# A change to a kernel

A Trainium2 kernel in Tile for eight cores. Each change is traced through the code before it is run; then its result is given, and at the end why.

## The inputs

From the reference program:

~~~python
D_MODEL = 1024
BATCH = 1
SEQ = 2048
DEPTH = 1
HY_WIDTH = 512
HY_GROUPS = 8
HY_ORDER = 2
HY_EMB = 33
HY_BANDS = (HY_EMB - 1) // 2
HY_FILT_HIDDEN = 64
HY_FAST_DECAY = 0.3
HY_SLOW_DECAY = 1.5
HY_DECAY_TARGET = 1e-2
HY_MAX_DECAY = math.log(HY_DECAY_TARGET) / HY_FAST_DECAY
HY_MIN_DECAY = math.log(HY_DECAY_TARGET) / HY_SLOW_DECAY
HY_COLS = 3 * HY_WIDTH
RW_WIDTH = 512
RW_HEAD = 64
RW_HEADS = RW_WIDTH // RW_HEAD
RW_LORA_W = 64
RW_LORA_A = 64
RW_LORA_G = 128
RW_GN_EPS = 64e-5
RW_SIZES = [RW_WIDTH, RW_WIDTH, RW_WIDTH, RW_LORA_W, RW_LORA_W, RW_LORA_A, RW_LORA_A, RW_LORA_G]
RW_OFFSETS = [sum(RW_SIZES[:i + 1]) for i in range(len(RW_SIZES) - 1)]
RW_COLS = sum(RW_SIZES)
GATE_COLS = 2 * D_MODEL
IN_COLS = HY_COLS + RW_COLS + GATE_COLS
FFN_HIDDEN = ((8 * D_MODEL + 3 * 256 - 1) // (3 * 256)) * 256
DN_ALPHA = (2.0 * DEPTH) ** 0.25
DN_BETA = (8.0 * DEPTH) ** -0.25
LN_EPS = 1e-5
kernel_name = "hyena_rwkv7_gated_hybrid_encoder_layer"
~~~

The reference program's inputs, by name, type and shape, before any split over the cores:

~~~text
x: bfloat16 [1, 2048, 1024]
w_in: bfloat16 [1, 1024, 5504]
hy_conv_w: bfloat16 [1, 3, 1536]
hy_conv_b: bfloat16 [1, 1536]
hy_filt_w1: bfloat16 [1, 33, 64]
hy_filt_b1: bfloat16 [1, 64]
hy_filt_w2: bfloat16 [1, 64, 64]
hy_filt_b2: bfloat16 [1, 64]
hy_filt_w3: bfloat16 [1, 64, 64]
hy_filt_b3: bfloat16 [1, 64]
hy_filt_w4: bfloat16 [1, 64, 2048]
hy_sin_freq: bfloat16 [1, 3, 64]
hy_skip: bfloat16 [1, 2, 512]
rw_mu: bfloat16 [1, 1920]
rw_w0: bfloat16 [1, 2, 512]
rw_w2: bfloat16 [1, 2, 64, 512]
rw_a0: bfloat16 [1, 2, 512]
rw_a2: bfloat16 [1, 2, 64, 512]
rw_g2: bfloat16 [1, 128, 512]
rw_k_k: bfloat16 [1, 512]
rw_k_a: bfloat16 [1, 512]
rw_r_k: bfloat16 [1, 8, 64]
rw_gn_w: bfloat16 [1, 512]
rw_gn_b: bfloat16 [1, 512]
w_hy_out: bfloat16 [1, 512, 1024]
w_rw_out: bfloat16 [1, 512, 1024]
w_o: bfloat16 [1, 1024, 1024]
ln1_w: bfloat16 [1, 1024]
ln1_b: bfloat16 [1, 1024]
ffn_w_gate: bfloat16 [1, 1024, 2816]
ffn_w_up: bfloat16 [1, 1024, 2816]
ffn_w_down: bfloat16 [1, 2816, 1024]
ln2_w: bfloat16 [1, 1024]
ln2_b: bfloat16 [1, 1024]
~~~

## The kernel

This version passes the check below. Parts that the changes do not touch are left out, as marked.

~~~python
import math
import ml_dtypes
import numpy as np
import concourse.bass as bass
from concourse import mybir
from concourse.kernels.custom_comms.mesh import (
    tile_mesh_allgather_device,
    tile_mesh_alltoall_device,
)
F32 = mybir.dt.float32
BF = mybir.dt.bfloat16
ACTF = mybir.ActivationFunctionType
ALU = mybir.AluOpType
AX = mybir.AxisListType
L = 2048
D = 1024
FF = 2816
ALPHA = 2.0 ** 0.25
KAPPA = math.exp(-0.5)
ALLC = ("core_a", "core_b", "hbm")
DBG = None
bf = ml_dtypes.bfloat16
def input_shard_spec():
    return {
        "rw_w0": (None, None, ALLC),
        "rw_w2": (None, None, None, ALLC),
        "rw_a0": (None, None, ALLC),
        "rw_a2": (None, None, None, ALLC),
        "rw_g2": (None, None, ALLC),
        "rw_k_k": (None, ALLC),
        "rw_k_a": (None, ALLC),
        "rw_r_k": (None, ALLC, None),
        "rw_gn_w": (None, ALLC),
        "rw_gn_b": (None, ALLC),
        "hy_skip": (None, None, ALLC),
    }
def _consts():
    c = {}
    n1 = np.arange(16)[:, None]
    q = np.arange(32)
    k1q = np.where(q <= 16, q, q - 16)
    ang = 2 * np.pi * n1 * k1q[None] / 32
    f1 = np.where(q[None] <= 16, np.cos(ang), -np.sin(ang))
    F1 = np.zeros((128, 256))
    for cc in range(8):
        F1[cc * 16:(cc + 1) * 16, cc * 32:(cc + 1) * 32] = f1
    c["F1"] = F1.astype(bf)
    wgt = np.where((k1q == 0) | (k1q == 16), 1.0, 2.0) / 4096
    f3 = (np.where(q[None] <= 16, np.cos(ang), -np.sin(ang)) * wgt[None]).T
    F3 = np.zeros((128, 2, 128))
    for half in range(2):
        for cc in range(4):
            F3[cc * 32:(cc + 1) * 32, half, (half * 4 + cc) * 16:(half * 4 + cc + 1) * 16] = f3
    c["F3"] = F3.reshape(128, 256).astype(bf)
    n2 = np.arange(128)[:, None, None]
    k1 = np.arange(17)[None, :, None]
    k2 = np.arange(128)[None, None, :]
    th = 2 * np.pi * ((n2 * k1 + 32 * n2 * k2) % 4096) / 4096
    c["FW"] = np.stack([np.cos(th), -np.sin(th), np.sin(th)], axis=2).reshape(128, -1).astype(bf)
    thT = th.transpose(2, 1, 0)
    c["IW"] = np.stack([np.cos(thT), np.sin(thT), -np.sin(thT)], axis=2).reshape(128, -1).astype(bf)
    t = np.linspace(0.0, 1.0, L, dtype=np.float32)
    w = (2.0 * math.pi * np.arange(L, dtype=np.float32) / L).astype(np.float32)
    f = np.linspace(1e-4, 15, 16, dtype=np.float32)
    a = (w[:, None] * f[None]).astype(np.float32)
    feats = np.concatenate([t[:, None], np.cos(a), -np.sin(a)], axis=1).T
    ft = np.concatenate([feats[:, :1024], feats[:, 1024:]], axis=0).astype(np.float32)
    c["feat"] = ft
    mx, mn = math.log(1e-2) / 0.3, math.log(1e-2) / 1.5
    dl = np.abs(np.linspace(mn, mx, 512, dtype=np.float32))
    c["win"] = np.exp(-t[None] * dl[:, None]).astype(bf)
    p = np.arange(128)
    pd, pt = p // 64, p % 64
    same = pd[:, None] == pd[None]
    fwdrow = pd[:, None] == 0
    s, tt = pt[:, None], pt[None]
    strictT = same & np.where(fwdrow, s < tt, s > tt)
    colt = np.arange(64)[None]
    inclT = np.where(fwdrow, s <= colt, s >= colt)
    half = lambda a: np.concatenate([a[:64, :64], a[64:, 64:]], axis=0)
    c["mB"] = np.concatenate([-1.0 * half(strictT), 1.0 * inclT], axis=1).astype(bf)
    lv = []
    for l in range(6):
        m = 1 << l
        blk = (pt[:, None] // (2 * m)) == (pt[None] // (2 * m))
        off = np.where(fwdrow, (s // m) > (tt // m), (s // m) < (tt // m))
        lv.append((same & blk & off) * 1.0 + np.eye(128))
    lv.append(lv[0].T)
    c["mL"] = np.concatenate([half(m) for m in lv], axis=1).astype(bf)
    eye = np.eye(128)
    c["I4"] = np.asarray(eye).astype(bf)
    c["Ic"] = np.tile(half(np.asarray(eye)), (1, 4)).astype(bf)
    sel = np.zeros((128, 64))
    sel[64:] = np.eye(64)
    c["sel"] = sel.astype(bf)
    c["okn"] = np.stack([p < 64, p >= 64], axis=1).astype(bf)
    sm = np.ones((128, 520), np.float32)
    sm[:, ::65] = 0
    c["sm"] = sm.astype(bf)
    eg = np.ones((8, 2), np.float32)
    eg[0, 0] = 0
    eg[7, 1] = 0
    c["eg"] = eg
    pm = np.zeros((8, 128), np.float32)
    pm[0::2, :64] = 1
    pm[1::2, 64:] = 1
    c["pm"] = pm
    sg = np.where(p < 64, 1.0, -1.0)
    pc = np.zeros((128, 8), np.float32)
    pc[:, 0] = np.where(p < 64, 0.0, -1.0)
    pc[:, 1] = np.where(p < 64, -1.0, 0.0)
    pc[:, 2] = -KAPPA * sg
    pc[:, 3] = KAPPA * sg
    c["pc"] = pc
    return c
def kernel(tc, ins, outs):
    nc = tc.nc
    out = outs[0]
    pid = nc.partition_id()
    RG = [list(range(8))]
    CN = {k: nc.inline_tensor(np.ascontiguousarray(v), name="cst_" + k) for k, v in _consts().items()}
    def dump(name, ap):
        if DBG is not None:
            DBG(nc, name, ap)
    load = {"A": 0.0, "D": 0.0}
    def busy(a=0.0, d=0.0):
        load["A"] += a
        load["D"] += d
        top = max(load["A"], load["D"]) - 2.5
        load["A"] = max(load["A"], top)
        load["D"] = max(load["D"], top)
    def cp(o, i, n=512):
        ca, cd = n / 1200 + 0.06, n / 960 + 0.07
        if load["A"] + ca <= load["D"] + cd:
            busy(a=ca)
            nc.scalar.copy(o, i)
        else:
            busy(d=cd)
            nc.vector.tensor_copy(o, i)
    def cpb(o, i, b, n=512):
        ca, cd = n / 1200 + 0.06, n / 960 + 0.07
        if load["A"] + ca <= load["D"] + cd:
            busy(a=ca)
            nc.scalar.activation(o, i, ACTF.Identity, bias=b)
        else:
            busy(d=cd)
            nc.vector.tensor_scalar(o, i, b, None, ALU.add)
    def drive(*gens):
        live = [[e[0], e[1], e[2] if len(e) > 2 else 0.0] for e in gens]
        while live:
            it = min(live, key=lambda x: x[2] / x[1])
            try:
                c = next(it[0])
                it[2] += c or 1.0
                yield c
            except StopIteration:
                live.remove(it)
    def pool(name, side="left"):
        return tc.sbuf_pool(name=name, bufs=1, side=side, reuse_waits="tile")
    cmPs = tc.psum_pool(name="ps", bufs=8)
    psp = cmPs.__enter__()
    cmDr = tc.tile_pool(name="dr", bufs=1, space=bass.MemoryType.DRAM)
    dr = cmDr.__enter__()
    def ps(dt=F32):
        return psp.tile([128, 512 if dt == F32 else 1024], dt, tag="b", name="psb")
    hyS = dr.tile([192, L], BF, name="hyS")
    fS = dr.tile([256, L], BF, name="fS")
    hyA = dr.tile([8, 64, 256], BF, name="hyA")
    hyR = dr.tile([8, 64, 256], BF, name="hyR")
    rwA = dr.tile([8, 64, 256], BF, name="rwA")
    rwR = dr.tile([8, 64, 256], BF, name="rwR")
    oA = dr.tile([2, 128, D], BF, name="oA")
    def const(name, dt=BF, pool=None, q=None):
        a = CN[name]
        t = pool.tile(list(a.shape), dt, name="c_" + name)
        (q or nc.sync).dma_start(out=t[:], in_=a[:, :])
        return t
    cmP = pool("pers")
    pers = cmP.__enter__()
    cmM = pool("mix", "right")
    mp = cmM.__enter__()
    cmH = pool("hyc")
    hy = cmH.__enter__()
    I4 = const("I4", pool=pers)
    ID = I4[:, 0:128]
    mhalf = pers.tile([128, 16], F32, name="mhalf")
    nc.vector.memset(mhalf[:], -0.5)
    xTo = pers.tile([128, 8, 258], BF, name="xTo")
    w_in = ins["w_in"][0, :, :].rearrange("(k p) c -> p k c", p=128)
    kxa = mp.tile([128, L], BF, name="kxa")
    rda = mp.tile([128, L], BF, name="rda")
    cvc = mp.tile([128, L], BF, name="cvc")
    LA = mp.tile([128, 8, 768], BF, name="LA")
    LAv = LA[:].rearrange("p s (j t) -> p s j t", j=3)
    LAc = LA[:].rearrange("p s (j c t) -> p s j c t", j=3, c=4)
    FW = hy.tile([128, 17 * 384], BF, name="FW")
    IW = hy.tile([128, 17 * 384], BF, name="IW")
    FWv = FW[:].rearrange("p (a b c) -> p a b c", a=17, b=3)
    IWv = IW[:].rearrange("p (a b c) -> p a b c", a=17, b=3)
    F1 = hy.tile([128, 256], BF, name="F1")
    F3 = hy.tile([128, 256], BF, name="F3")
    F3v = F3[:].rearrange("p (a b) -> p a b", a=2)
    H = [hy.tile([128, 17, 2, 64], BF, name=f"H{o}") for o in range(2)]
    zP = [hy.tile([128, 8, 128], BF, name=f"zP{j}") for j in range(3)]
    cmR = pool("proj", "right")
    pp = cmR.__enter__()
    um = [pp.tile([128, L], BF, name=f"um{mt}") for mt in range(3)]
    a0 = [pp.tile([128, L + 2], BF, name=f"a0{mt}") for mt in range(3)]
    a2 = [pp.tile([128, L + 2], BF, name=f"a2{mt}") for mt in range(3)]
    wp = pp.tile([128, 8, 384], BF, name="wp")
    wl_ = mp.tile([128, 3120], BF, name="wl", tag="pre0", bufs=1)
    wl = wl_[:, 0:3072].rearrange("p (k c) -> p k c", k=8)
    xo_ = mp.tile([128, 2080], BF, name="xo", tag="pre1", bufs=1)
    xo = xo_[:, 0:2048].rearrange("p (a d) -> p a d", a=2)
    xh = pp.tile([2, D], BF, name="xh")
# ... lines 216 to 220 left out
    cr = pp.tile([4, 3, 64], BF, name="cr")
    mr = pp.tile([1, 12, 64], BF, name="mr")
# ... lines 223 to 226 left out
    wst = pp.tile([64, 3, 64], BF, name="wst")
    nc.vector.memset(wst[:, 0, :], 0.0)
    gq.dma_start(out=wst[0:33, 0, :], in_=ins["hy_filt_w1"][0, :, :])
    edge = pp.tile([128, 2], F32, name="edge")
# ... lines 231 to 237 left out
    cf = pp.tile([128, 6, 4], F32, name="cf")
    dg3 = pp.tile([128, 3, 3, 128], BF, name="dg3")
# ... lines 240 to 259 left out
    def cps(o, i, c):
        if load["A"] + 0.48 <= load["D"] + 0.6:
            busy(a=0.48)
            nc.scalar.activation(o, i, ACTF.Copy, scale=c)
        else:
            busy(d=0.6)
            nc.vector.tensor_scalar(o, i, c, None, ALU.mult)
    xmine = [pp.tile([128, 8, 128], BF, name=f"xmine{i}") for i in range(2)]
    xTa = [pp.tile([128, 8, 8, 128], BF, name=f"xTa{i}") for i in range(2)]
    def conv(g, mts):
        a = g * 512
        for mt in mts:
# ... lines 272 to 279 left out
            if mt < 2:
                dst = (kxa, rda)[mt]
                nc.vector.tensor_copy(dst[0:64, a:a + 512], cv[64:128])
                busy(d=0.2)
                d3 = dst[64:128, :].rearrange("p (c t) -> p c t", t=64)
                nc.gpsimd.tensor_copy(d3[:, 24 - 8 * g:32 - 8 * g, :], cv[64:128].rearrange("p (c t) -> p c t", t=64)[:, ::-1, :])
            nc.sync.dma_start(out=hyS[(0, 2, 1)[mt] * 64:(0, 2, 1)[mt] * 64 + 64, a:a + 512], in_=cv[0:64])
            yield 0.2
    def ldP(t, src):
        nc.sync.dma_start(out=t[:], in_=src.flatten().rearrange("(g p m) -> p g m", g=8, p=128))
    def lora():
        pt = ps(BF)
# ... lines 292 to 294 left out
        mine = pp.tile([128, 3, 256], BF, name="mine")
        uls = []
        for j in range(3):
# ... lines 298 to 300 left out
            ul = pp.tile([128, 258], BF, name="ul", tag="ul", bufs=3)
# ... lines 302 to 304 left out
        one = pp.tile([128, 1], F32, name="one")
# ... lines 306 to 308 left out
        for j in range(3):
# ... lines 310 to 316 left out
            else:
                tl = pp.tile([128, 256], BF, name="tl")
                nc.scalar.activation(tl[:], pt[:, 0:256], ACTF.Tanh, scale=0.5)
                nc.vector.tensor_scalar(mine[:, 2, :], tl[:], 0.5, 0.5, ALU.mult, ALU.add)
        tile_mesh_allgather_device(tc, LA[:], mine[:].rearrange("p j t -> p (j t)"), "R p f -> S p R f", replica_groups=RG, stream="la")
    def proj():
        for (i, rh) in ((0, 0), (1, 0), (0, 1), (1, 1)):
            for mt in range(3):
# ... lines 325 to 329 left out
                u = pp.tile([128, 512], BF, name="u", tag="u", bufs=3)
# ... lines 331 to 343 left out
            if (i, rh) == (1, 0):
                yield from conv(0, (0, 1, 2))
            if (i, rh) == (0, 1):
                yield from conv(1, (0, 1, 2))
        yield from conv(3, (0, 1))
        yield from conv(2, (0, 1))
        yield from conv(3, (2,))
        yield from conv(2, (2,))
    cmF = pool("filt")
    fp = cmF.__enter__()
    pq = []
    feat = fp.tile([128, 1024], F32, name="feat")
    nc.vector.memset(feat[:], 0.0)
    w4r = fp.tile([64, 4, 64], BF, name="w4r")
    par = fp.tile([8, 2, 64], BF, name="fpar")
    win = fp.tile([128, L], BF, name="win")
    w4s = fp.tile([128, 4, 64], BF, name="w4s")
    wf = fp.tile([128, 3, 128], F32, name="wf")
# ... lines 362 to 371 left out
    w2l = mp.tile([128, 2, 64], BF, name="w2l")
    gq.dma_start(out=w2l[:, 0, :], in_=ins["rw_w2"][0, :, :, :].rearrange("d k c -> (d k) c"))
    gq.dma_start(out=w2l[:, 1, :], in_=ins["rw_a2"][0, :, :, :].rearrange("d k c -> (d k) c"))
    prr = mp.tile([5, 2, 64], BF, name="prr")
# ... lines 376 to 392 left out
    g2 = mp.tile([128, 64], BF, name="g2")
    gq.dma_start(out=g2[:], in_=ins["rw_g2"][0, :, :])
    gnw = mp.tile([128, 2, 64], BF, name="gnw")
    gq.dma_start(out=gnw[:, 0, :], in_=ins["rw_gn_w"][0:1, :].partition_broadcast(128))
    gq.dma_start(out=gnw[:, 1, :], in_=ins["rw_gn_b"][0:1, :].partition_broadcast(128))
    parm = mp.tile([128, 1], F32, name="parm")
# ... lines 399 to 407 left out
    def bcast(i):
        tile_mesh_allgather_device(tc, xTa[i][:].rearrange("p r k t -> p r (k t)"), xmine[i][:].rearrange("p k t -> p (k t)"), "R p f -> S p R f", replica_groups=RG, stream=f"x{i}")
    bcast(0)
    nc.gpsimd.dma_start(out=w4r[:], in_=ins["hy_filt_w4"][0, :, :].rearrange("k (a c) -> k a c", a=4)[:, :, bass.ds(pid * 64, 64)])
    lora()
    def filt():
# ... lines 414 to 421 left out
        pf = fp.tile([128, 8], F32, name="pf")
        nc.vector.tensor_copy(pf[:], pt[:, 0:8])
        sc = fp.tile([128, 3], F32, name="sc")
        nc.vector.tensor_scalar(sc[:], pf[:, 3:6], 1.0 / (2 * math.pi), None, ALU.mult)
        sb = fp.tile([128, 3], F32, name="sb")
# ... lines 427 to 432 left out
        W4 = fp.tile([128, 2, 2, 128], BF, name="W4")
# ... lines 434 to 440 left out
        MAGIC = 1.5 * 2.0 ** 23
        for j in range(3):
            hn = []
            for b in range(2):
# ... lines 445 to 447 left out
                yv = fp.tile([128, 512], F32, name="yv", tag="yv", bufs=2)
                nc.scalar.activation(yv[:], pt[:], ACTF.Identity, scale=sc[:, j:j + 1], bias=sb[:, j:j + 1])
                nv = fp.tile([128, 512], F32, name="nv", tag="nv", bufs=2)
# ... lines 451 to 454 left out
                hc = fp.tile([128, 512], F32 if j < 2 else BF, name=f"hc{min(j, 1)}{b}", tag=f"hc{j // 2}{b}", bufs=1)
# ... lines 456 to 460 left out
        for o in range(2):
            for h in range(2):
                fch = fp.tile([128, 1024], BF, name="fch", tag="fch", bufs=2)
# ... lines 464 to 478 left out
            yield 1
        yield from early(hcur[1])
    def filth():
        for o in range(2):
            Af = fb.tile([128, 17, 4, 64], BF, name="Af")
# ... lines 484 to 507 left out
    def ldfw():
        yield 1
        for (t, tv, nm) in ((FW, FWv, "FW"), (IW, IWv, "IW")):
            nc.sync.dma_start(out=t[:], in_=CN[nm][:, :])
            yield 1
    w2s = mp.tile([128, 2, 2, 128], BF, name="w2s")
    pr = mp.tile([128, 8], F32, name="pr")
    rkw = mp.tile([128, 2], BF, name="rkw")
    p0 = mp.tile([128, 3120], BF, name="p0", tag="pre0", bufs=1)
    p1 = mp.tile([128, 2080], BF, name="p1", tag="pre1", bufs=1)
    c65 = lambda a: a.rearrange("p (c t) -> p c t", t=65)
    sg65 = c65(p0[:, 0:1040].bitcast(F32))
    EP, EN = c65(p0[:, 1040:1560]), c65(p0[:, 1560:2080])
# ... lines 521 to 526 left out
    def lor(pt, j, g):
        gb = 3 - g
        rev = LAc[:, 2 * gb:2 * gb + 2, j][:, ::-1, ::-1, :]
        nc.tensor.matmul(pt[:], w2s[:, 0, j, :], LAv[:, 2 * g:2 * g + 2, j, :], start=True, stop=False)
        nc.tensor.matmul(pt[:], w2s[:, 1, j, :], rev, start=False, stop=True)
    tots = mp.tile([128, 32], F32, name="tots")
    def feat_a(g):
# ... lines 534 to 541 left out
        ta = mp.tile([128, 512], BF, name="ta", tag="ta")
# ... lines 543 to 557 left out
    zro = mp.tile([128, 1], F32, name="zro")
    def early(after):
# ... lines 560 to 571 left out
        yield 1
        yield from feat_a(0)
    for _ in drive((proj(), 4 * (6.3 + 2.4), 2), (filt(), 36), (ldfw(), 10, 3)):
        pass
    cmF.__exit__(None, None, None)
    cmG = pool("filtb")
    fb = cmG.__enter__()
    for j in range(3):
        ldP(zP[j], hyS[j * 64:(j + 1) * 64, :])
    cmR.__exit__(None, None, None)
    cmV = pool("rw", "right")
    rw = cmV.__enter__()
    def hyena():
        hw = T["hw"]
        z = zP[0]
        for o in range(2):
            As = hw.tile([128, 17, 2, 64], BF, name="As", tag="As", bufs=1)
# ... lines 589 to 597 left out
            Bs = hw.tile([128, 64, 32], BF, name="Bs", tag="Bs", bufs=1)
            Yl = []
            for kb in range(5):
# ... lines 601 to 610 left out
                Xs, T1, T2 = (hw.tile([128, 4, 2, 64], BF, name=n_, tag=n_, bufs=b_) for n_, b_ in (("Xs", 1), ("T1", 2), ("T2", 2)))
                Ys = hw.tile([128, 4, 2, 64], BF, name="Ys", tag="Ys", bufs=5)
# ... lines 613 to 638 left out
            Bt = hw.tile([128, 16, 128], BF, name="Bt", tag="Bt", bufs=1)
# ... lines 640 to 646 left out
            zn = hw.tile([128, 8, 128], BF, name="zn", tag="zn", bufs=1)
# ... lines 648 to 660 left out
    FY = rw.tile([128, 2, 32, 64], BF, name="FY")
    FT, Y1 = FY[:, 0], FY[:, 1]
    SS = rw.tile([128, 32, 64], BF, name="SS")
    Dc = rw.tile([128, 32], F32, name="Dc")
    bon = rw.tile([128, 2, 16], F32, name="bon")
    W1 = rw.tile([128, 16, 64], BF, name="W1")
    W2 = rw.tile([128, 16, 64], F32, name="W2")
    cmT = pool("rt", "right")
    rt = cmT.__enter__()
    Vt = rt.tile([128, 16, 64], BF, name="Vt")
    GT = rt.tile([128, 16, 64], BF, name="GT")
    ARs = [rt.tile([128, 8, 128], BF, name=f"AR{i}") for i in range(2)]
    Bbs = [rt.tile([128, 8, 64], BF, name=f"Bb{i}") for i in range(2)]
    Kbs = [rt.tile([128, 8, 64], BF, name=f"Kb{i}") for i in range(2)]
    Icv = Ic[:].rearrange("p (a c) -> p a c", a=4)
    HS = (slice(0, 64), slice(64, 128))
    def feat_g(g):
        if g > 0:
            yield from feat_a(g)
        sl = slice(g * 512, (g + 1) * 512)
        AR, Bbd, Kbd = ARs[g % 2], Bbs[g % 2], Kbs[g % 2]
        rd, kx = rda[:, sl], kxa[:, sl]
        kq = rt.tile([128, 512], BF, name="kq", tag="kq")
# ... lines 684 to 687 left out
        n4 = rt.tile([128, 8], F32, name="n4", tag="n4", bufs=2)
        nc.vector.tensor_scalar(n4[:], pn[:, 0:8], 1e-24, None, ALU.max)
        nc.gpsimd.tensor_tensor(n4[:], n4[:], mhalf[:, 0:8], ALU.pow)
        kd = rt.tile([128, 512], BF, name="kd", tag="kd")
# ... lines 692 to 694 left out
        nb4 = rt.tile([128, 8, 64], BF, name="nb4", tag="nb4")
# ... lines 696 to 699 left out
        kk = rt.tile([128, 512], BF, name="kk", tag="kk")
# ... lines 701 to 703 left out
        bb = rt.tile([128, 512], BF, name="bb", tag="bb")
        nc.vector.tensor_tensor(bb[:], kk[:], aa, ALU.mult)
        rk = rt.tile([128, 512], BF, name="rk", tag="rk")
# ... lines 707 to 740 left out
    def bonus():
        nc.gpsimd.tensor_tensor(bon[:, 0, :], bon[:, 0, :], bon[:, 1, :], ALU.add)
        for q in range(4):
            gs = slice(q * 4, (q + 1) * 4)
            nc.gpsimd.tensor_tensor(W2[:, gs, :], Vt[:, gs, :], bon[:, 0, gs].unsqueeze(2).to_broadcast([128, 4, 64]), ALU.mult)
            nc.gpsimd.tensor_tensor(W2[:, gs, :], W2[:, gs, :], gnw[:, 1:2, :].to_broadcast([128, 4, 64]), ALU.add)
            nc.gpsimd.tensor_tensor(W2[:, gs, :], W2[:, gs, :], GT[:, gs, :], ALU.mult)
            yield 1
    GQ = {}
    def mat_g(g):
        AR, Bb, Kb = ARs[g % 2], Bbs[g % 2], Kbs[g % 2]
        S = [dict(), dict()]
# ... lines 753 to 755 left out
        def mm2(o, lt, rh, start=True, stop=True):
            for s in HS:
                mm(o[s], lt[s], rh[s], start=start, stop=stop)
        GQ["GQ", g] = GQg = rw.tile([128, 2, 8, 64], BF, name="GQg", tag="GQg", bufs=2)
        idh = ID[:, 0:64], ID[:, 64:128]
        for hf in range(2):
# ... lines 762 to 764 left out
            d["nb"] = rt.tile([128, 4, 128], BF, name="nb", tag="nb", bufs=3)
            d["nk"] = rt.tile([128, 4, 128], BF, name="nk", tag="nk", bufs=3)
            vv = rt.tile([128, 4, 2, 64], BF, name="vv", tag="vv", bufs=2)
            nc.gpsimd.tensor_copy(vv[:, :, 0, :], cv3[:, i0:i0 + 4])
            nc.gpsimd.tensor_copy(vv[:, :, 1, :], cv3[:, 28 - i0:32 - i0][:, ::-1])
            for (dst, lt) in ((d["nb"], Bb), (d["nk"], Kb)):
                pt = ps()
                for i in range(4):
                    mm2(pt[:, i * 128:(i + 1) * 128], lt[:, c0 + i, :], AR[:, c0 + i, :])
                nc.vector.tensor_tensor(dst[:], c4v(pt[:], 128), mB[:].unsqueeze(1).to_broadcast([128, 4, 128]), ALU.mult)
                busy(d=0.6)
                yield 0.6
            d["nbi"] = rt.tile([128, 4, 64], BF, name="nbi", tag="nbi", bufs=2)
            nc.gpsimd.tensor_tensor(d["nbi"][:], d["nb"][:, :, 0:64], Icv, ALU.add)
            d["bk"] = rt.tile([128, 2, 4, 64], BF, name="bk", tag="bk", bufs=2)
# ... lines 780 to 786 left out
            d["na"] = rt.tile([128, 4, 128], BF, name="na", tag="na", bufs=2)
# ... lines 788 to 794 left out
            vd = d["vd"] = rt.tile([128, 4, 64], BF, name="vd", tag="vd", bufs=3)
            cp(vd[:], c4v(pt[:, 256:512]), 256)
            yield 0.6
            d["XT"] = rt.tile([128, 4, 64], BF, name="XTn", tag="XTn", bufs=4)
# ... lines 799 to 801 left out
        for hf in range(2):
# ... lines 803 to 807 left out
            d["X"] = rt.tile([128, 4, 64], BF, name="Xn", tag="Xn", bufs=4)
# ... lines 809 to 813 left out
        for lvl in range(1, 6):
            for hf in range(2):
# ... lines 816 to 819 left out
                d["P"] = rt.tile([128, 4, 64], BF, name="Pm", tag="Pm", bufs=4)
# ... lines 821 to 823 left out
            for hf in range(2):
                d = S[hf]
                oX, oXT = d["X"], d["XT"]
                if lvl < 5:
# ... lines 828 to 830 left out
                    d["X"] = rt.tile([128, 4, 64], BF, name="Xn", tag="Xn", bufs=4)
# ... lines 832 to 835 left out
                d["XT"] = rt.tile([128, 4, 64], BF, name="XTn", tag="XTn", bufs=4)
                cp(d["XT"][:], c4v(pt[:, 0:256]), 256)
                yield 1.2
        for hf in range(2):
            d = S[hf]
            M = d["M"] = rt.tile([128, 4, 128], BF, name="M", tag="M", bufs=2)
# ... lines 842 to 890 left out
    def rwkv():
        for c in feat_g(0):
            yield 2.2 * c
        for g in range(4):
            gens = [(mat_g(g), 30)]
            if g < 3:
                gens.append((feat_g(g + 1), 9))
            else:
                gens.append((bonus(), 5))
            if g > 0:
                gens.append((recur(g - 1), 4.5))
            yield from drive(*gens)
    RB = 10
    T = {}
    def wtile():
        return T["tp"].tile([128, 8, 256], BF, name="wgt", tag="wgt", bufs=RB)
    wgs = []
    def left():
        yield from filth()
        cmG.__exit__(None, None, None)
        cmW = pool("hw")
        T["hw"] = cmW.__enter__()
        yield from hyena()
        cmW.__exit__(None, None, None)
        cmH.__exit__(None, None, None)
        T["cm"] = pool("tail")
        tp = T["tp"] = T["cm"].__enter__()
        who = tp.tile([128, 4, D], BF, name="who")
        zt = T["zt"] = tp.tile([128, 4, 256], BF, name="zt")
        mixh = T["mixh"] = tp.tile([128, 8, 256], BF, name="mixh")
        gat = T["gat"] = tp.tile([128, 8, 256], BF, name="gat")
# ... lines 922 to 926 left out
        for _ in range(12):
            yield 1
        tile_mesh_alltoall_device(tc, hyR[:].rearrange("r c t -> (r c t)"), hyA[:].rearrange("r c t -> (r c t)"), "R (S c) -> S (R c)", replica_groups=RG)
        nc.sync.dma_start(out=zt[:], in_=hyR[:].rearrange("r c t -> (r c) t").rearrange("(k p) t -> p k t", p=128))
    gatA = rw.tile([128, 8, 256], BF, name="gatA")
    def gates_a():
        wa = []
        for m in range(4):
            w = rw.tile([128, 8, 256], BF, name="wga", tag="wga", bufs=2)
            nc.sync.dma_start(out=w[:], in_=w_in[:, :, 3456 + m * 256:3712 + m * 256])
            wa.append(w)
            if m > 0:
                yield from gate(wa[m - 1], gatA[:, 2 * m - 2:2 * m, :], rt)
        yield from gate(wa[3], gatA[:, 6:8, :], rt)
    def gate(w, o, pl):
            pt = ps()
            for j in range(2):
                for k in range(8):
                    nc.tensor.matmul(pt[:, j * 256:(j + 1) * 256], w[:, k, j * 128:(j + 1) * 128], xTo[:, k, 1:257], start=(k == 0), stop=(k == 7))
                    if k % 4 == 3:
                        yield 0.55
            tg = pl.tile([128, 512], BF, name="tg", tag="tg", bufs=1)
            nc.scalar.activation(tg[:], pt[:], ACTF.Tanh, scale=0.5)
            nc.vector.tensor_scalar(o, tg[:].rearrange("p (a b) -> p a b", a=2), 0.5, 0.5, ALU.mult, ALU.add)
    def gates():
        tp, gat, who, zt, mixh = (T[k] for k in ("tp", "gat", "who", "zt", "mixh"))
        for m in range(4):
            yield from gate(wgs[m], gat[:, 2 * m:2 * m + 2, :], tp)
        for m2 in range(4):
            pt = ps()
            for j in range(2):
                m = m2 * 2 + j
                for k in range(4):
                    nc.tensor.matmul(pt[:, j * 256:(j + 1) * 256], who[:, k, m * 128:(m + 1) * 128], zt[:, k, :], start=(k == 0), stop=(k == 3))
                yield 0.55
            nc.vector.tensor_tensor(mixh[:, m2 * 2:m2 * 2 + 2, :], pt[:].rearrange("p (a b) -> p a b", a=2), gatA[:, m2 * 2:m2 * 2 + 2, :], ALU.mult)
    load.update(A=0.0, D=0.0)
    for _ in drive((rwkv(), 175), (left(), 60, -9), (gates_a(), 7)):
        pass
    cmT.__exit__(None, None, None)
    tp, mixh, gat = (T[k] for k in ("tp", "mixh", "gat"))
    cmL = T["cm"]
    cmB = pool("tailb")
    tb = cmB.__enter__()
    whr = tb.tile([128, 8, D], BF, name="whr")
    zr = tb.tile([128, 8, 256], BF, name="zr")
    wo = tb.tile([128, 8, D], BF, name="wo")
    lnb = tb.tile([128, 4, D], BF, name="lnb")
    xown = tb.tile([128, 2, D], BF, name="xown")
    nc.sync.dma_start(out=whr[:, 0:4], in_=ins["w_rw_out"][0, :, :].rearrange("(k p) c -> p k c", p=128))
    nc.sync.dma_start(out=wo[:], in_=ins["w_o"][0, :, :].rearrange("(k p) c -> p k c", p=128))
    nc.sync.dma_start(out=xown[:], in_=ins["x"][0, bass.ds(pid * 256, 256), :].rearrange("(a p) d -> p a d", p=128))
    for j, nm in enumerate(("ln1_w", "ln1_b", "ln2_w", "ln2_b")):
        nc.sync.dma_start(out=lnb[:, j, :], in_=ins[nm][0:1, :].partition_broadcast(128))
    cm2 = pool("rw2", "right")
    rw2 = cm2.__enter__()
    yT = rw2.tile([128, 16, 128], BF, name="yT")
    TL = (list(range(4, 12)), [0, 1, 2, 3, 12, 13, 14, 15])
    gd_ = [dict(), dict()]
    def gn_stats(part):
        if part == 0:
            while step[0] < 24:
                yield 0.5
        pf_, pb_ = ps(), ps()
        for n, a in enumerate(TL[part]):
            for c in (2 * a, 2 * a + 1):
                r0 = (c % 2) * 64
                for p_, s, i in ((pf_, HS[0], c), (pb_, HS[1], 31 - c)):
                    o_ = p_[r0:r0 + 64, n * 64:n * 64 + 64]
                    nc.tensor.matmul(o_, ID[s, s], Y1[s, i, :], start=True, stop=False)
                    nc.tensor.matmul(o_, FT[s, i, :], SS[s, i, :], start=False, stop=True)
        yy = rw2.tile([128, 8, 64], F32, name=f"yy{part}")
        nc.scalar.copy(yy[:], pf_[:].rearrange("p (a v) -> p a v", v=64))
        nc.vector.tensor_tensor(yy[:], yy[:], pb_[:].rearrange("p (a v) -> p a v", v=64), ALU.add)
        yield 0.5
        st = rw2.tile([128, 4, 8], F32, name=f"st{part}")
        sq = rw2.tile([128, 8, 64], F32, name=f"sq{part}")
        nc.scalar.activation(sq[:], yy[:], ACTF.Square)
        nc.vector.tensor_reduce(st[:, 0, :], yy[:], AX.X, ALU.add)
        yield 0.5
        nc.vector.tensor_reduce(st[:, 1, :], sq[:], AX.X, ALU.add)
        yield 0.5
        nc.vector.tensor_scalar(st[:, 0:2, :], st[:, 0:2, :], 1.0 / 64, None, ALU.mult)
        nc.vector.tensor_tensor(st[:, 2, :], st[:, 0, :], st[:, 0, :], ALU.mult)
        nc.vector.tensor_tensor(st[:, 3, :], st[:, 1, :], st[:, 2, :], ALU.subtract)
        nc.vector.tensor_scalar(st[:, 3, :], st[:, 3, :], 0.0, 64e-5, ALU.max, ALU.add)
        nc.gpsimd.tensor_tensor(st[:, 3, :], st[:, 3, :], mhalf[:, 0:8], ALU.pow)
        yield 0.5
        gd_[part].update(yy=yy, st=st)
    def gn_norm(part, n0, n1, e):
        d = gd_[part]
        yy, st = d["yy"], d["st"]
        if "yr" not in d:
            d["yr"] = rw2.tile([128, 8, 2, 64], BF, name=f"yr{part}")
            d["yn"] = rw2.tile([128, 8, 64], F32, name=f"yn{part}")
        yr, yn = d["yr"], d["yn"]
        n = n1 - n0
        a0 = TL[part][n0]
        e.tensor_tensor(yn[:, n0:n1], yy[:, n0:n1], st[:, 0, n0:n1].unsqueeze(2).to_broadcast([128, n, 64]), ALU.subtract)
        e.tensor_tensor(yn[:, n0:n1], yn[:, n0:n1], st[:, 3, n0:n1].unsqueeze(2).to_broadcast([128, n, 64]), ALU.mult)
        e.tensor_tensor(yn[:, n0:n1], yn[:, n0:n1], W1[:, a0:a0 + n, :], ALU.mult)
        for dd in range(2):
            e.tensor_tensor(yr[:, n0:n1, dd, :], yn[:, n0:n1], W2[:, a0:a0 + n, :], ALU.add)
    def gn_out(part, n0, n1):
        n = n1 - n0
        a0 = TL[part][n0]
        pt = ps(BF)
        for i in range(n0, n1):
            nc.tensor.transpose(pt[:, (i - n0) * 128:(i - n0 + 1) * 128], gd_[part]["yr"][:, i].rearrange("p a v -> p (a v)"), ID)
        nc.scalar.activation(yT[:, a0:a0 + n, :], pt[:, 0:n * 128].rearrange("p (a t) -> p a t", t=128), ACTF.Copy, scale=parm[:])
    gt_ = gates()
    def fill(c):
        while c > 0:
            r = next(gt_, None)
            if r is None:
                return
            c -= r
    for _ in drive((recur(3), 3.5), (gn_stats(0), 4)):
        fill(0.3)
    for _ in gn_stats(1):
        fill(0.5)
    gn_norm(0, 0, 4, nc.gpsimd)
    gn_norm(1, 0, 4, nc.vector)
    gn_norm(1, 4, 8, nc.vector)
    gn_norm(0, 4, 8, nc.vector)
    fill(3)
    gn_out(1, 0, 4)
    fill(1)
    gn_out(1, 4, 8)
    fill(1)
    gn_out(0, 0, 4)
    gn_out(0, 4, 8)
    dump("yT", yT[:])
    tile_mesh_alltoall_device(tc, zr[:], yT[:].rearrange("p (r a) t -> p r (a t)", a=2), replica_groups=RG)
    fill(100)
    cm2.__exit__(None, None, None)
    cmV.__exit__(None, None, None)
    cmM.__exit__(None, None, None)
    cmD = pool("tail2", "right")
    td = cmD.__enter__()
    wgv = ins["ffn_w_gate"][0, :, :].rearrange("(k p) c -> p k c", p=128)
    wuv = ins["ffn_w_up"][0, :, :].rearrange("(k p) c -> p k c", p=128)
    wdv = ins["ffn_w_down"][0, :, :].rearrange("(k p) c -> p k c", p=128)
    fw = []
    def ldw(mb):
        fw.append((wtile(), wtile()))
        if mb in (2, 3, 4):
            for t in fw[mb]:
                nc.gpsimd.tensor_copy(t[:, 0, 0:1], zr[:, 7, 0:1])
        nc.sync.dma_start(out=fw[mb][0][:], in_=wgv[:, :, mb * 256:(mb + 1) * 256])
        nc.sync.dma_start(out=fw[mb][1][:], in_=wuv[:, :, mb * 256:(mb + 1) * 256])
    for mb in range(RB // 2):
        ldw(mb)
    mix = mixh
    zm = td.tile([128, 4, 256], BF, name="zm")
    nc.vector.tensor_tensor(zm[:], zr[:, 0:8:2, :], zr[:, 1:8:2, :], ALU.add)
    for m2 in range(4):
        pt = ps()
        for j in range(2):
            m = m2 * 2 + j
            for k in range(4):
                nc.tensor.matmul(pt[:, j * 256:(j + 1) * 256], whr[:, k, m * 128:(m + 1) * 128], zm[:, k, :], start=(k == 0), stop=(k == 3))
        ga = td.tile([128, 2, 256], BF, name="ga", tag="ga", bufs=2)
        nc.vector.tensor_tensor(ga[:], pt[:].rearrange("p (a b) -> p a b", a=2), gat[:, m2 * 2:m2 * 2 + 2, :], ALU.mult)
        nc.vector.tensor_tensor(mix[:, m2 * 2:m2 * 2 + 2, :], ga[:], mixh[:, m2 * 2:m2 * 2 + 2, :], ALU.add)
    dump("mix", mix[:])
    def lnorm(zfn, j, o, o2=None):
        bs = td.tile([128, 2, 6], F32, name="bs", tag="bs", bufs=2)
        mv = td.tile([128, 2], F32, name="mv", tag="mv", bufs=2)
        rs = td.tile([128, 2], F32, name="rs", tag="rs", bufs=2)
        zz = td.tile([128, D], F32, name="zz", tag="zz", bufs=2)
        for h in range(2):
            hs = slice(h * 512, (h + 1) * 512)
            zfn(zz[:, hs], h)
            nc.vector.bn_stats(bs[:, h, :], zz[:, hs])
        nc.vector.bn_aggr(mv[:], bs[:])
        nc.vector.tensor_scalar(rs[:, 0:1], mv[:, 1:2], 1e-5, None, ALU.add)
        nc.gpsimd.tensor_tensor(rs[:, 0:1], rs[:, 0:1], mhalf[:, 0:1], ALU.pow)
        nc.vector.tensor_scalar(rs[:, 1:2], mv[:, 0:1], rs[:, 0:1], -1.0, ALU.mult, ALU.mult)
        for h in range(2):
            hs = slice(h * 512, (h + 1) * 512)
            if j == 0:
                nc.scalar.activation(zz[:, hs], zz[:, hs], ACTF.Identity, bias=rs[:, 1:2], scale=rs[:, 0:1])
                nc.vector.tensor_tensor(zz[:, hs], zz[:, hs], lnb[:, 0, hs], ALU.mult)
                nc.vector.tensor_tensor(o[:, hs], zz[:, hs], lnb[:, 1, hs], ALU.add)
                nc.gpsimd.tensor_tensor(o2[:, hs], zz[:, hs], lnb[:, 1, hs], ALU.add)
            else:
                zn_ = td.tile([128, 512], BF, name="zn_", tag="zn_", bufs=2)
                nc.scalar.activation(zn_[:], zz[:, hs], ACTF.Identity, bias=rs[:, 1:2], scale=rs[:, 0:1])
                nc.vector.tensor_tensor(zn_[:], zn_[:], lnb[:, 2, hs], ALU.mult)
                nc.vector.tensor_tensor(o[:, hs], zn_[:], lnb[:, 3, hs], ALU.add)
    x1 = td.tile([128, 2, D], F32, name="x1")
    x1b = td.tile([128, 2, D], BF, name="x1b")
    x1T = [td.tile([128, 8, 128], BF, name=f"x1T{tt}") for tt in range(2)]
    for tt in range(2):
        def z1(o, h):
            pt = ps()
            for k in range(8):
                nc.tensor.matmul(pt[:], mix[:, k, tt * 128:(tt + 1) * 128], wo[:, k, h * 512:(h + 1) * 512], start=(k == 0), stop=(k == 7))
            nc.vector.scalar_tensor_tensor(o, xown[:, tt, h * 512:(h + 1) * 512], ALPHA, pt[:], ALU.mult, ALU.add)
        lnorm(z1, 0, x1b[:, tt, :], x1[:, tt, :])
    for tt in range(2):
        pt = ps(BF)
        for h in range(2):
            hs = slice(h * 512, (h + 1) * 512)
            for k in range(h * 4, h * 4 + 4):
                nc.tensor.transpose(pt[:, k * 128:(k + 1) * 128], x1b[:, tt, k * 128:(k + 1) * 128], ID)
        nc.vector.tensor_copy(x1T[tt][:], pt[:].rearrange("p (k t) -> p k t", k=8))
    dump("x1", x1[:])
    wd = td.tile([128, 22, D], BF, name="wd")
    for i in range(6):
        nc.gpsimd.tensor_copy(wd[:, 4 * i, 0:1], zr[:, 7, 0:1])
    hT = td.tile([128, 22, 2, 128], BF, name="hT")
    def ffn_m(m, wgt, wut, tts):
        mm = m % 2
        pt = ps()
        for tt in tts:
            for (j, wt) in ((0, wgt), (1, wut)):
                o0 = j * 256 + tt * 128
                for k in range(8):
                    nc.tensor.matmul(pt[:, o0:o0 + 128], wt[:, k, mm * 128:(mm + 1) * 128], x1T[tt][:, k, :], start=(k == 0), stop=(k == 7))
        a, b = tts[0] * 128, tts[-1] * 128 + 128
        sl_ = td.tile([128, 256], BF, name="sl_", tag="sl_", bufs=3)
        nc.scalar.activation(sl_[:, a:b], pt[:, a:b], ACTF.Silu)
        nc.vector.tensor_tensor(hT[:, m].rearrange("p a t -> p (a t)")[:, a:b], pt[:, 256 + a:256 + b], sl_[:, a:b], ALU.mult)
    EARLY = 2
    for mb in range(EARLY):
        for mm in range(2):
            ffn_m(mb * 2 + mm, *fw[mb], (0,))
    for mb in range(EARLY):
        for mm in range(2):
            ffn_m(mb * 2 + mm, *fw[mb], (1,))
        if mb + RB // 2 < 11:
            ldw(mb + RB // 2)
    for mb in range(EARLY, 11):
        for mm in range(2):
            ffn_m(mb * 2 + mm, *fw[mb], (0, 1))
        if mb + RB // 2 < 11:
            ldw(mb + RB // 2)
        if mb >= 5:
            i = mb - 5
            nc.sync.dma_start(out=wd[:, i * 4:min(i * 4 + 4, 22), :], in_=wdv[:, i * 4:min(i * 4 + 4, 22), :])
    ob = td.tile([128, 2, D], BF, name="ob")
    oAll = [whr[:], wo[:]]
    for tt in range(2):
        def z2(o, h):
            pt = ps()
            for k in range(22):
                nc.tensor.matmul(pt[:], hT[:, k, tt, :], wd[:, k, h * 512:(h + 1) * 512], start=(k == 0), stop=(k == 21))
            nc.vector.scalar_tensor_tensor(o, x1[:, tt, h * 512:(h + 1) * 512], ALPHA, pt[:], ALU.mult, ALU.add)
        lnorm(z2, 1, ob[:, tt, :])
        tile_mesh_allgather_device(tc, oAll[tt], ob[:, tt, :], "R p f -> S p R f", replica_groups=RG)
        ov = out[0, :, :].rearrange("(r a p) d -> p a r d", a=2, p=128)[:, tt]
        nc.sync.dma_start(out=ov[:, 0:4], in_=oAll[tt][:, 0:4, :])
        nc.scalar.dma_start(out=ov[:, 4:8], in_=oAll[tt][:, 4:8, :])
    for cm in (cmD, cmB, cmL, cmP, cmDr, cmPs):
        cm.__exit__(None, None, None)
~~~

## The check

Each version is built for the chip and then run in the instruction-level simulator with its race detector on. The run must end, and the outputs must be finite and agree with the reference within bounds. A version can fail by a data race, a semaphore race, a deadlock, NaN or inf, wrong values, a read of memory that it has not written, or a refusal by the build. The simulator fills memory that was never written with NaN and refuses most reads of bytes that still belong to an earlier tile. Tile gives a tile its slot at its first write; tiles of one tag take their slots in the order in which the code first writes them, while other ready work may be reordered; a deadlock over slots is found when the kernel is built.

## Change 1, to the kernel above

~~~diff
--- before.py
+++ after.py
@@ -2,6 +2,8 @@
 import ml_dtypes
 import numpy as np
 import concourse.bass as bass
+from concourse.libnrt import PhysicalAddress, get_dma_mask_from_physical, logical_to_physical_core_id
+from concourse.kernels.custom_comms.operand import DstId, remote_transfer
 from concourse import mybir
 from concourse.kernels.custom_comms.mesh import (
     tile_mesh_allgather_device,
@@ -1168,6 +1170,23 @@
             nc.sync.dma_start(out=wd[:, i * 4:min(i * 4 + 4, 22), :], in_=wdv[:, i * 4:min(i * 4 + 4, 22), :])
     ob = td.tile([128, 2, D], BF, name="ob")
     oAll = [whr[:], wo[:]]
+    def send0(tt):
+        with tc.collective(replica_groups=RG, shared_outs=[oAll[tt]], sems=1) as cc:
+            for arm in tc.SwitchCoreId([mybir.EngineType.Pool]):
+                r = arm.logical % 8
+                base = arm.logical - r
+                phys = [logical_to_physical_core_id(base + q, arm.node_id_4, trn_type="TRN2") for q in range(8)]
+                masks = [get_dma_mask_from_physical(p_, phys[0]) for p_ in phys]
+                to = PhysicalAddress.from_phys(phys[0])
+                cc.remote_dma_fused([remote_transfer(
+                    dst_ids=[DstId(rid=to.rid, pnc=to.pnc)],
+                    dma_engine_mask=masks[r],
+                    remote_sem=cc.sems[0].sem,
+                    src=ob[:, tt, :],
+                    dst=oAll[tt][:, r, :],
+                )])
+                if r == 0:
+                    cc.wait_inc(cc.sems[0], sum(bin(m_).count("1") for m_ in masks), acquire=[oAll[tt]])
     for tt in range(2):
         def z2(o, h):
             pt = ps()
@@ -1175,7 +1194,7 @@
                 nc.tensor.matmul(pt[:], hT[:, k, tt, :], wd[:, k, h * 512:(h + 1) * 512], start=(k == 0), stop=(k == 21))
             nc.vector.scalar_tensor_tensor(o, x1[:, tt, h * 512:(h + 1) * 512], ALPHA, pt[:], ALU.mult, ALU.add)
         lnorm(z2, 1, ob[:, tt, :])
-        tile_mesh_allgather_device(tc, oAll[tt], ob[:, tt, :], "R p f -> S p R f", replica_groups=RG)
+        send0(tt)
         ov = out[0, :, :].rearrange("(r a p) d -> p a r d", a=2, p=128)[:, tt]
         nc.sync.dma_start(out=ov[:, 0:4], in_=oAll[tt][:, 0:4, :])
         nc.scalar.dma_start(out=ov[:, 4:8], in_=oAll[tt][:, 4:8, :])
~~~

### Trace

1. The diff, hunk by hunk.
 - Imports: adds `PhysicalAddress`, `get_dma_mask_from_physical`, `logical_to_physical_core_id`, `DstId` and `remote_transfer`.
 - New `send0(tt)`: a collective with `shared_outs=[oAll[tt]]` and one semaphore, and a per-core switch on Pool. One remote transfer goes from `ob[:, tt, :]` to `oAll[tt][:, r, :]` at `phys[0]`, and there is a wait only under `if r == 0`.
 - Call site: `tile_mesh_allgather_device(tc, oAll[tt], ob[:, tt, :], "R p f -> S p R f", ...)` becomes `send0(tt)`. The two output DMAs after it do not change.
 - No pool, tag, tile or PSUM bank changes.

2. Names and shapes. `ob` is `[128, 2, 1024]` BF, so `ob[:, tt, :]` is `[128, 1024]`. `oAll[0]` is `whr[:]` and `oAll[1]` is `wo[:]`, both `[128, 8, 1024]` BF, so `oAll[tt][:, r, :]` is `[128, 1024]`. Source and destination agree at 2 KiB per partition, in SBUF on both sides, with the partition in dim 0. `mybir` is imported. The signatures of the custom-communication helpers are not printed, so nothing is concluded from them.

3. Destinations by core. `to = PhysicalAddress.from_phys(phys[0])` does not depend on `r`.
 - r = 0 sends its block to core 0, slice 0.
 - r = 3 sends its block to core 0, slice 3.
 - r = 7 sends its block to core 0, slice 7.
 
 Core 0 receives slices 0 to 7, all eight, with no overlap. Cores 1 to 7 receive nothing: `dst_ids` has one entry and it names core 0. The removed allgather put every rank's block on every core; that delivery is gone for seven cores.

4. Does the wait on core 0 count the right total? Each sender r uses `masks[r]`, and the wait is for the sum of the set bits of the eight masks. If each engine in a mask posts one increment, as the Trainium skill's page on DMA describes for participating engines, the sum is reached only when every sender's engines have landed their data. A partial arrival from several senders cannot meet the full sum. `acquire=[oAll[tt]]` ties the later reads on core 0 to that wait. Each `tt` opens its own collective. On the printed lines the count closes for core 0; how the remote helper increments is not printed.

5. Can a remote block land on core 0 while `whr` or `wo` is still being read there? `whr` is last read by the matmuls with `whr[:, k, ...]` before `mix`, and `wo` by those in `z1`. Core 0's own `ob` depends on them through `x1` and `hT`, but a faster peer's send does not. Ordering must come from the collective, which names `oAll[tt]` in `shared_outs`; collectives carry ready signals that peers wait for. The declared buffer is the one written, and it is declared on all cores, so this suspicion has a line against it: `shared_outs=[oAll[tt]]`.

6. Does `ob` stay intact while it is sent? `ob[:, 0, :]` and `ob[:, 1, :]` are disjoint, each written once by `lnorm(z2, 1, ob[:, tt, :])`. No later instruction rewrites them, so a sender without a wait does not have its source overwritten. `td` is closed only at the end of the kernel.

7. What do the output DMAs read on core 0? `ov[:, 0:4]` from `oAll[tt][:, 0:4, :]` on SP and `ov[:, 4:8]` from `oAll[tt][:, 4:8, :]` on ACT. All eight slices have arrived after the wait, so core 0's `out` is complete for both `tt`.

8. What do the same two DMAs read on core 5? They stand outside the switch and outside `if r == 0`, so every core issues them. At tt = 0 the buffer is `whr`. Its only local write is
 `nc.sync.dma_start(out=whr[:, 0:4], in_=ins["w_rw_out"]...)`.
 That covers k = 0 to 3, 8 KiB of the 16 KiB per partition. All lines after the allocation of `whr` are printed. The reader `whr[:, k, ...]` runs k = 0 to 3 only, and no line but the old allgather wrote `whr[:, 4:8]`. With step 3, core 5 has no writer for slices 4 to 7.

9. Follow that read. On cores 1 to 7, `nc.scalar.dma_start(out=ov[:, 4:8], in_=oAll[tt][:, 4:8, :])` reads 8 KiB per partition that the tile has never held. Those bytes are either never written, hence NaN, or remain from an earlier left-side pool such as `filt`, `filtb` or `hw`, which the simulator refuses to hand over. Declaring `shared_outs` states that the buffer is an output of the collective; it moves no bytes onto those cores. The read comes on any schedule.

10. The other halves on cores 1 to 7. At tt = 0, `oAll[0][:, 0:4]` still holds `w_rw_out` rows, and at tt = 1 all of `wo` holds `w_o`, which was loaded whole. Those reads are legal but copy weights into `out`, which is finite and wrong. This would be seen only in a comparison of these cores' outputs; whether the comparison takes core 0 alone is not shown.

11. Does a missing wait hang a core? Cores 1 to 7 have no wait on `cc.sems[0]`, and no increment goes to their copy. Core 0's wait depends only on sends that each core reaches after its own `lnorm`. No cycle appears.

12. Weighing. Transfer shapes, core 0's count and the source lifetime close. The faults are the read of unwritten `whr[:, 4:8]` on seven cores at tt = 0, certain on every schedule and met while the kernel runs, and weight values in those cores' `out`, met only at the comparison. The first ranks first. The remaining chance of a pass lies in a check that looks at core 0 alone and tolerates those stale bytes. The forecast is a failure by reading memory not written, at the ACT output DMA for tt = 0.

Verdict before the run: it reads memory that it has not written, or goes out of bounds (chance of passing: 25 in 100).

### Result

The version read memory that it had not written, or went out of bounds.

~~~text
concourse.bass_interp.WorkerFailure: Worker process crashed during simulation: 8 (exit code 1)
Worker 8 raised RuntimeError: Attempt to read data for sbuf tensor whr_4432 (id: 423) accessed memory that's potentially conflicting with
- um0_143 (line 209, id: 22)
- fch_626 (line 465, id: 109)
- fch_635 (line 465, 
~~~

## Trying a fix

Step 9 found this fault: the refused read of `whr_4432` is the `oAll[0][:, 4:8, :]` output read, and `um0_143` and `fch_626` are earlier tiles in its bytes. The message is cut after `fch_635`. Both output DMAs must run only on the receiving core.

~~~diff
--- before.py
+++ after.py
@@ -1197,6 +1197,8 @@
         send0(tt)
         ov = out[0, :, :].rearrange("(r a p) d -> p a r d", a=2, p=128)[:, tt]
-        nc.sync.dma_start(out=ov[:, 0:4], in_=oAll[tt][:, 0:4, :])
-        nc.scalar.dma_start(out=ov[:, 4:8], in_=oAll[tt][:, 4:8, :])
+        for arm in tc.SwitchCoreId([mybir.EngineType.Pool]):
+            if arm.logical % 8 == 0:
+                nc.gpsimd.dma_start(out=ov[:, 0:4], in_=oAll[tt][:, 0:4, :])
+                nc.gpsimd.dma_start(out=ov[:, 4:8], in_=oAll[tt][:, 4:8, :])
     for cm in (cmD, cmB, cmL, cmP, cmDr, cmPs):
         cm.__exit__(None, None, None)
~~~

Only core 0, which receives all eight slices, now reads `oAll[tt]`, so neither the unwritten half of `whr` nor the weights in `wo` reach an output DMA. The DMAs move to Pool because the switch names that engine. The new risk is that cores 1 to 7 leave `out` unwritten: a check that compares every core would then find NaN or wrong values. Whether it does is not shown, and that is the larger doubt. Chance of passing: 60 in 100.

The patched version failed with a semaphore race.

~~~text
concourse.bass_interp.WorkerRaceCondition: Worker process crashed during simulation: 1 (exit code 1)
Worker 1 raised bass_rust.SemaphoreRace: Pool (I-5919) waits for semaphore $252 monotonic_252 >= 48, which can be met by core 0 (I-5912) (incremented it to 34), core 1 (I-5912) (incremented it to 36), core 3 (I-5912) (incremented it to 38), core 5 (I-5912) (incremented it to 40), core 7 (I-5912) (incremented it to 42), core 6 (I-5912) (incremented it to 44), core 2 (I-5912) (incremented it to 46), core 4 (I-5912) (incremented it to 48) and also by core 1 (I-5912) (incremented it to 36), core 3 (I-5912) (incremented it to 38), core 5 (I-5912) (incremented it to 40), core 7 (I-5912) (incremented [cut]
~~~

### A second try, on top of the first

The refused read is gone; a fault that it hid now shows. On core 0, Pool (I-5919) waits for `$252` >= 48, and the eight I-5912 increments, one from each core and 2 each, lift the count from 32 to 48. A second way to 48 starts at core 1, without core 0's 34; the message is cut before its substitute. That is likely a ready signal of the tt = 1 collective. Cores 1 to 7 receive no tt = 0 block, which change 1 brought, so nothing printed holds this signal behind core 0's wait. Such a signal is ordered neither after the wait nor after the counted increments. A repair must leave no uncounted later send: one collective after both `lnorm(z2, ...)` calls sends all of `ob`. `wd[:, 0:16]` holds both blocks of every rank and is dead after `z2`.

~~~diff
--- before.py
+++ after.py
@@ -1170,7 +1170,6 @@
             nc.sync.dma_start(out=wd[:, i * 4:min(i * 4 + 4, 22), :], in_=wdv[:, i * 4:min(i * 4 + 4, 22), :])
     ob = td.tile([128, 2, D], BF, name="ob")
-    oAll = [whr[:], wo[:]]
-    def send0(tt):
-        with tc.collective(replica_groups=RG, shared_outs=[oAll[tt]], sems=1) as cc:
+    def send0():
+        with tc.collective(replica_groups=RG, shared_outs=[wd[:]], sems=1) as cc:
             for arm in tc.SwitchCoreId([mybir.EngineType.Pool]):
                 r = arm.logical % 8
@@ -1183,9 +1182,9 @@
                     dma_engine_mask=masks[r],
                     remote_sem=cc.sems[0].sem,
-                    src=ob[:, tt, :],
-                    dst=oAll[tt][:, r, :],
+                    src=ob[:],
+                    dst=wd[:, 2 * r:2 * r + 2, :],
                 )])
                 if r == 0:
-                    cc.wait_inc(cc.sems[0], sum(bin(m_).count("1") for m_ in masks), acquire=[oAll[tt]])
+                    cc.wait_inc(cc.sems[0], sum(bin(m_).count("1") for m_ in masks), acquire=[wd[:]])
     for tt in range(2):
         def z2(o, h):
@@ -1195,10 +1194,10 @@
             nc.vector.scalar_tensor_tensor(o, x1[:, tt, h * 512:(h + 1) * 512], ALPHA, pt[:], ALU.mult, ALU.add)
         lnorm(z2, 1, ob[:, tt, :])
-        send0(tt)
-        ov = out[0, :, :].rearrange("(r a p) d -> p a r d", a=2, p=128)[:, tt]
-        for arm in tc.SwitchCoreId([mybir.EngineType.Pool]):
-            if arm.logical % 8 == 0:
-                nc.gpsimd.dma_start(out=ov[:, 0:4], in_=oAll[tt][:, 0:4, :])
-                nc.gpsimd.dma_start(out=ov[:, 4:8], in_=oAll[tt][:, 4:8, :])
+    send0()
+    ov = out[0, :, :].rearrange("(c p) d -> p c d", p=128)
+    for arm in tc.SwitchCoreId([mybir.EngineType.Pool]):
+        if arm.logical % 8 == 0:
+            nc.gpsimd.dma_start(out=ov[:, 0:8], in_=wd[:, 0:8, :])
+            nc.gpsimd.dma_start(out=ov[:, 8:16], in_=wd[:, 8:16, :])
     for cm in (cmD, cmB, cmL, cmP, cmDr, cmPs):
         cm.__exit__(None, None, None)
~~~

All sends of the final gather now belong to one collective, and no collective follows it, so nothing can stand in for a counted increment. Row 2r + a of `wd` matches output block (r, a), and readiness of `wd` follows the last `z2` matmuls. No space is added. The new risks are a 4 KiB row in one remote transfer and, still unsettled, a comparison of `out` on cores 1 to 7, which stays unwritten. Chance of passing: 62 in 100.

The patched version passed the check.

The patched version was not run on a chip; its pass confirms the two edits together, and no run tested the `wd` edit alone. It cures both faults but adds more order than needed: the tt = 0 send now waits for the second `lnorm(z2, ...)`, and the output DMAs leave SP and ACT. `out` on cores 1 to 7 stays unwritten. "Both output DMAs must run only on the receiving core" is too strong, since the refused read was of `whr[:, 4:8]` alone and `wo` was loaded whole. "A repair must leave no uncounted later send" is false: such a send is safe when it is ordered after the wait or after the counted increments.

## Why change 1 failed

The first rule comes from the check as stated: the simulator refuses most reads of a tile's bytes that the tile has not written. Before the change, `tile_mesh_allgather_device` filled all eight slices on every core and so protected both output DMAs.

The second fault is in the wait for `$252` >= 48. For a wait for at least a count, an increment that the wait did not count is safe only when it is ordered after the wait or after the increments that the wait counted. This rule is settled from the tools' source. With two collectives, nothing printed gives a peer's tt = 1 ready signal either order. The message is cut before it names the increment that replaces core 0's, so that this is a tt = 1 ready signal is inferred; the pass with one collective agrees with it. One collective leaves no such signal.

On a chip (not run) the DMA would likely copy stale bytes into those same `out` regions of cores 1 to 7, which hold no layer output in the patched version either. Core 0 receives all eight slices, so to the unwritten read only the checker objects.

The trace in hindsight. The forecast was right, by the real cause; steps 8 and 9 decided it.

Step 4 closes only the count on `cc.sems[0]`; it does not look at the wait for the ready signals that step 5 names. A full sum does not show that every counted increment has landed when a later, unordered one can raise the same semaphore. The first try's run reported such a race on `$252`, which the refused read had hidden.

Step 11 is false in "Cores 1 to 7 have no wait on `cc.sems[0]`, and no increment goes to their copy". Output DMAs after the join wait for the largest total over the arms, and the join pads the other arms up to it. No hang still follows.

Step 9 is too narrow in "an earlier left-side pool": the message also lists `um0`, from `pool("proj", "right")`.

The weights in `out` on cores 1 to 7 are gone from the patched version, where those cores write no `out` at all. It passed, so the check evidently does not reject their values, which settles the doubt of step 10.

To carry over. When an all-to-all delivery is narrowed to one core, list every read of the destination that all cores still execute, and find which local line writes each slice of it on the cores that no longer receive. Then check what orders each sender's next send or ready signal after the receiver's wait or after the increments that this wait counted.
